# A change to a kernel

A Trainium2 kernel in Tile for eight cores. Each change is traced through the code before it is run; then its result is given, and at the end why.

## The inputs

From the reference program:

~~~python
D_MODEL = 1024
BATCH = 1
SEQ = 512
DEPTH = 1
GRID_W = 64
CTX_LEN = 256
N_BRANCH = 4
MIX_WIDTH = D_MODEL // N_BRANCH
POOL_WINDOWS = (2, 4, 8, 16)
POOL_GROUPS = len(POOL_WINDOWS)
FNET_GROUPS = 4
HYENA_ORDER = 2
HYENA_BANDS = 16
HYENA_POS_DIM = 1 + 2 * HYENA_BANDS
HYENA_FILTER_HIDDEN = 64
HYENA_DECAY_TARGET = 1e-2
HYENA_FAST_DECAY = 0.3
HYENA_SLOW_DECAY = 1.5
HYENA_DECAY_SHIFT = 0.05
SHORT_CONV = 3
NA_HEAD_DIM = 64
NA_HEADS = MIX_WIDTH // NA_HEAD_DIM
NA_WIN_H = 8
NA_WIN_W = 16
FFN_HIDDEN = 2816
EPS = 1e-6
NEG_INF = -1e30
POOL_OFF = 0
FNET_OFF = POOL_OFF + MIX_WIDTH
HYENA_OFF = FNET_OFF + MIX_WIDTH
NA_OFF = HYENA_OFF + 3 * MIX_WIDTH
GATE_OFF = NA_OFF + 3 * MIX_WIDTH
IN_WIDTH = GATE_OFF + N_BRANCH * D_MODEL
kernel_name = 'hybrid_pool_fnet_hyena_natten_dit_block'
~~~

The reference program's inputs, by name, type and shape, before any split over the cores:

~~~text
x: bfloat16 [1, 512, 1024]
c: bfloat16 [1, 1024]
ctx: bfloat16 [1, 256, 1024]
c_ctx: bfloat16 [1024]
w_mod: bfloat16 [1, 1024, 6144]
b_mod: bfloat16 [1, 6144]
norm1_g: bfloat16 [1, 1024]
norm2_g: bfloat16 [1, 1024]
w_in: bfloat16 [1, 1024, 6144]
pool_w: bfloat16 [1, 4, 64, 64]
pool_scale: bfloat16 [1, 256]
hyena_conv_w: bfloat16 [1, 3, 768]
hyena_conv_b: bfloat16 [1, 768]
hyena_filt_w1: bfloat16 [1, 33, 64]
hyena_filt_b1: bfloat16 [1, 64]
hyena_filt_w2: bfloat16 [1, 64, 64]
hyena_filt_b2: bfloat16 [1, 64]
hyena_filt_w3: bfloat16 [1, 64, 1024]
hyena_filt_b3: bfloat16 [1, 1024]
hyena_freq: bfloat16 [1, 64]
hyena_skip: bfloat16 [1, 2, 256]
na_rpb: bfloat16 [1, 4, 15, 31]
w_branch: bfloat16 [1, 4, 256, 1024]
w_out: bfloat16 [1, 1024, 1024]
ffn_w_up: bfloat16 [1, 1024, 5632]
ffn_conv_w: bfloat16 [1, 3, 2816]
ffn_conv_b: bfloat16 [1, 2816]
ffn_w_down: bfloat16 [1, 2816, 1024]
final_norm_g: bfloat16 [1024]
~~~

## The kernel

This version passes the check below. Parts that the changes do not touch are left out, as marked.

~~~python
import math
import ml_dtypes
import numpy as np
import concourse.bass as bass
from concourse import mybir
from concourse.libnrt import CoreAddress, get_dma_mask_from_physical
from concourse.replica_groups import logical_to_physical_core_id
BF = mybir.dt.bfloat16
F32 = mybir.dt.float32
AF = mybir.ActivationFunctionType
OP = mybir.AluOpType
ALL = ("core_a", "core_b", "hbm")
QUAD = ("core_a", "core_b")
D, L, C, EPS = 1024, 512, 256, 1e-6
FH = 2816
def input_shard_spec():
    return {
        "pool_w": (None, QUAD, None, "hbm"),
        "pool_scale": (None, ALL),
        "hyena_skip": (None, None, ALL),
        "na_rpb": (None, QUAD, None, None),
        "w_branch": (None, None, None, ALL),
        "w_out": (None, None, ALL),
        "ffn_w_down": (None, ALL, None),
        "ffn_conv_w": (None, None, ALL),
        "ffn_conv_b": (None, ALL),
    }
def _bf(a):
    return np.ascontiguousarray(np.asarray(a, np.float64).astype(np.float32)).astype(ml_dtypes.bfloat16)
def _f32(a):
    return np.ascontiguousarray(np.asarray(a, np.float64).astype(np.float32))
def _rows(a):
    n = a.shape[0] // 128
    return a.reshape(n, 128, a.shape[1]).transpose(1, 0, 2).reshape(128, -1)
def _tables():
# ... lines 36 to 56 left out
    for gi, w in enumerate(wins):
        P = np.zeros((L, L))
        for o in range(L):
            lo, hi = max(0, o - w // 2), min(L, o - w // 2 + w)
            P[lo:hi, o] = 1.0 / (hi - lo)
            P[o, o] -= 1.0
        pt[gi, :, 0] = P[0:128, 0:128]
# ... lines 64 to 72 left out
    sign = np.tile((-1.0) ** np.arange(128)[None, :, None], (8, 1, 1))
# ... lines 74 to 81 left out
    tabs["mask"] = _f32(np.tile(np.where(ok, 0.0, -1e30)[::-1], (2, 1)))
    tabs["flip"] = _bf(np.kron(np.eye(2), np.eye(64)[::-1]))
    return tabs
def kernel(tc, ins, outs):
    nc = tc.nc
    ET = mybir.EngineType
    with (
        tc.sbuf_pool(name="sb", bufs=1) as sb,
        tc.psum_pool(name="pmm", bufs=6) as pmm,
        tc.psum_pool(name="psc", bufs=1) as psc,
        tc.tile_pool(name="dr", bufs=1, space=bass.MemoryType.DRAM) as dr,
        tc.manual_schedule(engines={ET.PE, ET.Activation, ET.DVE, ET.Pool, ET.SP}),
    ):
        _body(tc, ins, outs, sb, pmm, psc, dr)
def _body(tc, ins, outs, sb, pmm, psc, dr):
    nc = tc.nc
    V, S, G, T = nc.vector, nc.scalar, nc.gpsimd, nc.tensor
    X = mybir.AxisListType.X
# ... lines 100 to 105 left out
    def mm():
        return pmm.tile([128, 512], F32, name="mm")
    def tpt():
        return mm()[:].bitcast(BF)
    def tile(shape, dt, name, tag=None):
        return sb.tile(shape, dt, name=name, tag=tag or name)
    dma = nc.sync.dma_start
    recent = []
    def big(dst, src, after=None):
        i = nc.sync.dma_start(dst, src)
        for d in [after] * (after is not None) + recent[-5:-4]:
            tc.add_manual_dep(
                i.ins, d.ins.name,
                mybir.DependencyInfo(mybir.DependencyClass.Sync, mybir.DependencyReason.DATA),
                reason="bulk loads in flight",
            )
        recent.append(i)
        return i
# ... lines 124 to 139 left out
    PIECES = ((0, 4), (4, 8)), ((0, 4), (4, 6), (6, 8))
    rse = [[tile([128, 8, 32 * (b - a)], BF, f"rse{hf}{a}") for a, b in PIECES[hf]] for hf in range(2)]
    xt = tile([128, 2, 4, 64], BF, "xt")
    xe = [tile([128, 8, 256], BF, f"xe{i}") for i in range(2)]
    ctt = tile([128, 2, 4, 32], BF, "ctt")
    cte = tile([128, 8, 256], BF, "cte")
    wb_in = ins["w_branch"][0]
    bufs = [*xe, mAe, cte, mBe, yPe, yFe, yHe, yNe, *mge, *x1e, *sqe, *x1r, *rse[0], *rse[1]]
    with tc.collective(replica_groups=[list(range(8))], shared_outs=[a[:] for a in bufs], sems=len(bufs) + 2) as cc:
        sems = list(cc.sems)
# ... lines 150 to 207 left out
        V.memset(fe[:], EPS)
        def bcast(dst, src, pat, acq):
            sem = sems.pop(0)
            n = cc.remote_dma_broadcast_einops(dst, src, remote_sem=sem, **pat)
            cc.wait_inc(sem, n, acquire=[acq])
        AG = dict(repeat="R p f -> S p R f")
        YP = dict(repeat="R p s f -> S (R p) s f")
        def warm(n, w=512):
            ps = mm()
            for _ in range(n):
                T.matmul(ps[:, 0:w], ones[:], wsrc[:, 0:w], start=True, stop=True)
# ... lines 219 to 247 left out
        after = V.tensor_copy(xt[:, 1], tv[1][:, :, 0:64])
        bcast(xe[0][:], xt[:, 0].rearrange("p k t -> p (k t)"), AG, xe[0][:])
        psA = mm()
        for j in range(2):
            for k in range(8):
                T.matmul(psA[:, 2 * j:2 * j + 2], wA[:, k, 128 * j:128 * j + 128], cact[:, k, :], start=k == 0, stop=k == 7)
        V.tensor_copy(mA[:], psA[:, 0:4])
        bcast(mAe[:], mA[:], AG, mAe[:])
        bcast(xe[1][:], xt[:, 1].rearrange("p k t -> p (k t)"), AG, xe[1][:])
        S.activation(tiny[:, 1:2], tiny[:, 0:1], AF.Sin)
        for s in range(2):
# ... lines 259 to 277 left out
        def load_gate(b):
            for q in range(2):
                big(Wg[:, 4 * q:4 * q + 4, b, :], win[:, 4 * q:4 * q + 4, bass.ds(pid * 128 + 2048 + 1024 * b, 128)])
        load_gate(0)
        I2P = 1.0 / (2 * math.pi)
        MAGIC = 1.5 * 2.0 ** 23
# ... lines 284 to 286 left out
        def sin_reduce(ps):
            S.activation(yn[:], ps, AF.Identity, bias=magic[:, 0:1])
            V.scalar_tensor_tensor(yn[:], yn[:], MAGIC, ps, OP.subtract, OP.subtract)
# ... lines 290 to 306 left out
        V.tensor_copy(ctt[:, 1], tv[1][:, :, 64:96])
        bcast(cte[:], ctt[:].rearrange("p h k t -> p (h k t)"), AG, cte[:])
        G.memset(h1[64:65, :], 1.0)
        G.memset(h2[64:65, :], 1.0)
# ... lines 311 to 315 left out
        rows = dr.tile([15, 127], BF, name="rows", addr_space="Local")
# ... lines 317 to 327 left out
        for h in range(2):
            dma(bias[64 * h:64 * h + 64], bass.AP(rv.tensor, rv.offset, [[1, 64], [127, 15], [1, 64]]))
        for h, lo in ((0, 0), (1, 64)):
            G.tensor_tensor(
                B2[64 * h:64 * h + 64, lo:lo + 960].rearrange("p (d c) -> p d c", d=15),
                bias[64 * h:64 * h + 64],
                mask[64 * h:64 * h + 64].unsqueeze(1).to_broadcast([64, 15, 64]),
# ... lines 335 to 358 left out
        def load_up(q, s, after=None):
            big(Wup[:, 4 * q:4 * q + 4, 352 * s:352 * s + 352], wup[:, 4 * q:4 * q + 4, bass.ds(pid * 352 + FH * s, 352)], after)
        load_up(0, 1)
        load_up(1, 1)
        MT = ((0, 128), (128, 128), (256, 96))
        hT = tile([128, 8, 512], BF, "hT", "t6")
        hcT = tile([128, 8, 256], BF, "hcT", "t5")
        def shift_scale(dst, src, k, w, eng):
            dv = dst[:, k, :].rearrange("p (r t) -> p r t", r=8)
            if eng is S:
                S.activation(dv, src, AF.Identity, bias=bX[:, k, w:w + 1], scale=aX[:, k, w:w + 1])
            else:
                V.tensor_scalar(dv, src, aX[:, k, w:w + 1], bX[:, k, w:w + 1], OP.mult, OP.add)
        for k in range(8):
            shift_scale(hT, xe[k // 4][:, :, 64 * (k % 4):64 * (k % 4) + 64], k, 0, S if k in (1, 5) else V)
        V.scalar_tensor_tensor(w1f[:], w1b[:], I2P, fqb[0:34], OP.mult, OP.mult)
        for j in range(3):
            V.tensor_scalar(dg[0:96, j, :], ident[0:96, 0:96], pc[0:96, 72 + j:73 + j], None, OP.mult)
        def proj(ps, lo, n):
            for k in range(8):
                T.matmul(ps, W1[:, k, lo:lo + n], hT[:, k, :], start=k == 0, stop=k == 7)
        gt = tile([128, 4, 512], BF, "gt", "t2")
        def gate(b, hf):
            ps = mm()
            hs = slice(256 * hf, 256 * hf + 256)
            for j in range(2):
                for k in range(8):
                    T.matmul(ps[:, 256 * j:256 * j + 256], Wg[:, k, b + j, :], hT[:, k, hs], start=k == 0, stop=k == 7)
                    if j and k == 7:
                        S.activation(gt[:, b:b + 2, hs], ps[:].rearrange("p (j t) -> p j t", j=2), AF.Tanh, scale=0.5)
                    yield
        def step(g, n):
            for _ in range(n):
                next(g)
        psH = mm()
        proj(psH[0:96, :], 0, 96)
        psc0 = psc.tile([128, 2, 512], F32, name="sc")
# ... lines 396 to 399 left out
        V.scalar_tensor_tensor(w2f[:], w2b[:], I2P, fqb[:], OP.mult, OP.mult)
        S.activation(h1[0:64, :], yn[:], AF.Sin, scale=-2 * math.pi)
        psQ = mm()
        proj(psQ[:], 224, 128)
        qT = tile([64, 256], BF, "qT")
        kT = tile([64, 512], BF, "kT")
        psC = mm()
        for i in range(4):
            for j in range(3):
# ... lines 409 to 418 left out
        sin_reduce(psc0[0:64, 1, :])
        S.activation(h2[0:64, :], yn[:], AF.Sin, scale=-2 * math.pi)
        psF0 = mm()
        proj(psF0[:], 96, 128)
        uPF = tile([128, 512], BF, "uPF")
        S.copy(uPF[:], psF0[:])
        psV = mm()
        for i in range(4):
            for k in range(8):
                T.matmul(psV[:, 64 * i:64 * i + 64], hT[:, k, 128 * i:128 * i + 128], W1[:, k, 352:416], start=k == 0, stop=k == 7)
        vn = tile([128, 6, 64], BF, "vn")
        S.copy(vn[:, 0:4, :], psV[:, 0:256].rearrange("p (i c) -> p i c", i=4))
        def ctx_cols(ks, eng):
            for k in ks:
                shift_scale(hcT, cte[:, :, 32 * k:32 * k + 32], k, 1, eng)
        ctx_cols(range(5), V)
        ps3 = mm()
        for i in range(4):
            T.matmul(ps3[:, 128 * i:128 * i + 128], h2[:, 128 * i:128 * i + 128], w3b[:].rearrange("k s c -> k (s c)"), start=True, stop=True)
# ... lines 438 to 440 left out
        hpm = tile([128, 4, 2, 2, 64], BF, "hpm")
        for n, op in enumerate((OP.add, OP.subtract)):
            V.tensor_tensor(hpm[:, :, n, 0].rearrange("p i (o c) -> p i o c", o=2), hr5[:, :, :, 0, :], hr5[:, :, :, 1, :], op)
        hf0 = hr5[0:1, 0, :, 0, :].unsqueeze(1).to_broadcast([1, 2, 2, 32])
        V.tensor_copy(hpm[0:1, 0, :, 0].rearrange("p s (o c) -> p s o c", o=2), hf0)
        V.tensor_scalar(hpm[:, :, :, 1], hpm[:, :, :, 0], sgn, None, OP.mult)
        psM = mm()
        for i in range(4):
            T.matmul(psM[:, 96 * i:96 * i + 96], uPF[:, 128 * i:128 * i + 128], Mx[:], start=True, stop=True)
# ... lines 450 to 453 left out
        ctx_cols(range(5, 8), S)
        S.activation(vm[:, :, 3::2], vm[:, :, 2::2], AF.Copy, scale=sgn)
        def conv_fwd(z):
            psZ = mm()
            for s, tab in enumerate((hA, hB)):
                for ft in range(2):
                    lo = s * 128 + ft * 64
                    for i in range(4):
                        T.matmul(psZ[:, lo:lo + 64], tab[:, i, 128 * ft:128 * ft + 128], z[:, i, :], start=i == 0, stop=i == 3)
            return psZ
        def conv_mul(psZ, o):
            p1 = tile([128, 2, 128], F32, f"p1{o}", "p1")
            p2 = tile([128, 2, 128], F32, f"p2{o}", "p2")
            zv = psZ[:, 0:256].rearrange("p (s f c) -> p s f c", s=2, f=4)
            for a, p in ((0, p1), (1, p2)):
                V.tensor_tensor(p[:].rearrange("p s (f c) -> p s f c", f=4), zv, Kt[:, a, :, 32 * o:32 * o + 32].unsqueeze(1).to_broadcast([128, 2, 4, 32]), OP.mult)
            Y = tile([128, 2, 128], BF, f"Y{o}")
            V.tensor_tensor(Y[:, 0], p1[:, 0], p2[:, 1], OP.add)
            V.tensor_tensor(Y[:, 1], p1[:, 1], p2[:, 0], OP.subtract)
            return Y
        def conv_inv(Y, gate, dst):
            psI = mm()
            for i in range(4):
                for s, tab in enumerate((hA, hB)):
                    for ft in range(2):
                        T.matmul(psI[:, 64 * i:64 * i + 64], tab[:, ft, 128 * i:128 * i + 128], Y[:, s, 64 * ft:64 * ft + 64], start=s == 0 and ft == 0, stop=s == 1 and ft == 1)
            V.tensor_tensor(zt[:], psI[:, 0:256].rearrange("p (i h c) -> p i h c", i=4, h=2), gate, OP.mult)
            V.tensor_tensor(dst, zt[:, :, 0], zt[:, :, 1], OP.add)
        zt = tile([128, 4, 2, 32], F32, "zt")
        psZ = conv_fwd(uz[:].rearrange("p i h c -> p i (h c)"))
        psP = mm()
        for j in range(4):
            blocks = [(j, 0 if j == 0 else (2 if j == 3 else 1))]
            if j > 0:
                blocks.append((j - 1, 3))
            if j < 3:
                blocks.append((j + 1, 4))
            for n, (i, b) in enumerate(blocks):
                T.matmul(psP[0:32, 128 * j:128 * j + 128], vm[:, i, 0], ptab[:, b, :], start=n == 0, stop=n == len(blocks) - 1)
        psn = mm()
        ha5 = ha[:].rearrange("p (i o d c) -> p i d o c", i=4, o=2, d=2)
        for i in range(4):
            for d in range(2):
                T.matmul(psn[:, 0:64], ones[:], ha5[:, i, d], start=i == 0 and d == 0, stop=i == 3 and d == 1)
        nm = tile([128, 2, 32], F32, "nm")
        rn = tile([128, 2, 32], F32, "rn")
        V.tensor_scalar(nm[:], psn[:, 0:64].rearrange("p (o c) -> p o c", o=2), EPS, None, OP.add)
        tap = tile([1, 2, 64], BF, "tap")
        V.tensor_tensor(tap[:].rearrange("p h (o c) -> p h o c", o=2), skb[:].unsqueeze(1).to_broadcast([1, 2, 2, 32]), nm[0:1].unsqueeze(1).to_broadcast([1, 2, 2, 32]), OP.mult)
        psK = mm()
        for s in (1, 0):
            for ft in range(2):
                lo = 256 * s + 128 * ft
                for i in range(4):
                    T.matmul(psK[:, lo:lo + 128], kCS[:, s, i, 128 * ft:128 * ft + 128], hpm[:, i, s].rearrange("p h c -> p (h c)"), start=i == 0, stop=s == 1 and i == 3)
                if s == 0:
                    T.matmul(psK[:, lo:lo + 128], ones[0:1, :], tap[:].rearrange("p h c -> p (h c)"), start=False, stop=True)
        V.reciprocal(rn[:], nm[:])
        xg = tile([128, 4, 2, 2, 32], F32, "xg")
# ... lines 513 to 516 left out
        Y = conv_mul(psZ, 0)
        psX = mm()
        for k in range(8):
            T.matmul(psX[0:64, 0:256], W1[:, k, 288:352], hcT[:, k, :], start=k == 0, stop=k == 7)
# ... lines 521 to 527 left out
        S.copy(psf[:], psv[:])
        S.activation(yP[:], psP[0:32, :], AF.Identity, scale=psf[:, 0:1])
        bcast(yPe[:], yP[:].rearrange_multi_partition("(p s) f -> p s f", s=2), YP, yPe[:])
        S.activation(tiny[:, 1:2], tiny[:, 0:1], AF.Exp)
        z1 = tile([128, 4, 2, 32], BF, "z1")
        z2 = tile([128, 4, 32], BF, "z2")
        PT = tile([128, 6, 256], BF, "PT")
        def scores(t):
            sc = psc.tile([128, 2, 512], F32, name="sc")
            T.matmul(sc[:, 0, :], qT[:, 128 * t:128 * t + 128], kT[:], start=True, stop=False)
            T.matmul(sc[:, 0, :], flip[:], B2[:, bass.ds(hinv * 256 + (3 - 2 * t) * 64, 512)], start=False, stop=True)
            T.matmul(sc[:, 1, 0:256], qT[:, 128 * t:128 * t + 128], kcT[:], start=True, stop=True)
            scf = sc[:].rearrange("p b n -> p (b n)")[:, 0:768]
            nmx = tile([128, 1], F32, f"nmx{t}")
            V.tensor_reduce(nmx[:], scf, X, OP.max, negate=True)
            Pb = tile([128, 768], BF, f"Pb{t}")
            sm = tile([128, 1], F32, f"sm{t}")
            S.activation(Pb[:], scf, AF.Exp, bias=nmx[:, 0:1], accum_out=sm[:])
            return Pb, sm
        def soft(t, Pb, sm):
            V.reciprocal(sm[:], sm[:])
            V.tensor_scalar(Pb[:], Pb[:], sm[:, 0:1], None, OP.mult)
        def turn(t, Pb, eng):
            tp = tpt()
            for i in range(6):
                T.transpose(tp[:, 128 * i:128 * i + 128], Pb[:, 128 * i:128 * i + 128], ident[:])
            (S.copy if eng is S else V.tensor_copy)(PT[:, :, 128 * t:128 * t + 128], tp[:, 0:768].rearrange("p (i q) -> p i q", i=6))
        Pb0, sm0 = scores(0)
        g = gate(0, 0)
# ... lines 557 to 562 left out
        Y = conv_mul(psZ, 1)
        Pb1, sm1 = scores(1)
        psF = mm()
        for j in range(2):
            for n, (tab, lo) in enumerate(((fC, 2), (fS, 4))):
                for i in range(4):
                    T.matmul(psF[:, 64 * j:64 * j + 64], tab[:, i, 128 * j:128 * j + 128], vm[:, i, lo:lo + 2].rearrange("p h c -> p (h c)"), start=n == 0 and i == 0, stop=n == 1 and i == 3)
        yf = tile([128, 4, 32], BF, "yf")
        S.copy(yf[:].rearrange("p (h j) c -> p h j c", h=2), psF[:, 0:128].rearrange("p (j h c) -> p h j c", j=2, h=2))
# ... lines 572 to 579 left out
        S.copy(yF[:], tpf[0:32, 0:512])
        bcast(yFe[:], yF[:].rearrange_multi_partition("(p s) f -> p s f", s=2), YP, yFe[:])
        step(g, 6)
        turn(1, Pb1, V)
# ... lines 584 to 586 left out
        S.copy(yH[:], tph[0:32, 0:512])
        bcast(yHe[:], yH[:].rearrange_multi_partition("(p s) f -> p s f", s=2), YP, yHe[:])
        step(g, 2)
        psO = mm()
        for i in range(6):
            T.matmul(psO[0:64, 0:256], vn[:, i, :], PT[:, i, :], start=i == 0, stop=i == 5)
        after = V.tensor_copy(yN[:], psO[0:64, 0:256])
        bcast(yNe[:], yN[:].rearrange_multi_partition("(p s) f -> p s f", s=4), YP, yNe[:])
        wout = tile([128, 8, 128], BF, "wout")
        for q in range(2):
            big(wout[:, 4 * q:4 * q + 4, :], ins["w_out"][0].rearrange("(k p) n -> p k n", p=128)[:, 4 * q:4 * q + 4, :], after)
        mbt = [tile([128, 4, 256], BF, f"mbt{hf}", ("t9", "t11")[hf]) for hf in range(2)]
        msum = [tile([128, 256], BF, f"msum{hf}") for hf in range(2)]
        def branch(hf, bs):
            hs = slice(256 * hf, 256 * hf + 256)
            pss = mm()
            for b in bs:
                ps = pss[:, 256 * (b - bs[0]):256 * (b - bs[0]) + 256]
                if b < 3:
                    ye = (yPe, yFe, yHe)[b]
                    for s in range(2):
                        T.matmul(ps, wbr[:, b, s, :], ye[:, s, hs], start=s == 0, stop=s == 1)
                else:
                    for s in range(4):
                        T.matmul(ps, wna[:, hf, s, :], yNe[:, s, :], start=s == 0, stop=s == 3)
            n = len(bs)
            m = mbt[hf]
            V.scalar_tensor_tensor(m[:, bs[0]:bs[0] + n, :], gt[:, bs[0]:bs[0] + n, hs], 1.0, pss[:, 0:256 * n].rearrange("p (b t) -> p b t", b=n), OP.add, OP.mult)
            if n == 2:
                V.tensor_tensor(msum[hf][:], m[:, 0, :], m[:, 1, :], OP.add)
            elif bs[0] == 2:
                V.tensor_tensor(msum[hf][:], msum[hf][:], m[:, 2, :], OP.add)
            else:
                V.tensor_tensor(mg[hf][:], msum[hf][:], m[:, 3, :], OP.add)
        branch(0, (0, 1))
        tpx = tpt()
        for i in range(4):
            T.transpose(tpx[:, 128 * i:128 * i + 128], xoc[:, i, :], ident[:])
        for m, (lo, n) in enumerate(MT):
            T.transpose(tpx[0:n, 512 + 4 * m:516 + 4 * m], prc[:, lo:lo + n], ident[0:4, 0:4])
        xoT = tile([128, 512], F32, "xoT")
        S.copy(xoT[:], tpx[:, 0:512])
        cw = tile([128, 3, 4], F32, "cw")
        V.memset(cw[:], 0.0)
        for m, (lo, n) in enumerate(MT):
            V.tensor_copy(cw[0:n, m, :], tpx[0:n, 512 + 4 * m:516 + 4 * m])
        psB = mm()
        for j in range(4):
            for k in range(8):
                T.matmul(psB[:, j:j + 1], wB[:, k, 128 * j:128 * j + 128], cact[:, k, 0:1], start=k == 0, stop=k == 7)
        V.tensor_copy(mB[:], psB[:, 0:4])
        bcast(mBe[:], mB[:], AG, mBe[:])
        def share_merged(hf):
            bcast(mge[hf][:], mg[hf][:], AG, mge[hf][:])
        modB = tile([128, 32], F32, "modB")
        sh2 = tile([128, 8], BF, "sh2")
        a2 = tile([128, 8], F32, "a2")
        g1h = tile([128, 8], F32, "g1h")
        g1o = tile([128, 1], F32, "g1o")
        a2o = tile([128, 1], F32, "a2o")
        ga2 = tile([128, 1], F32, "ga2")
        xoa = tile([128, 512], F32, "xoa", "t12")
        UT = [(352 + lo, n) for lo, n in MT] + [(lo, n) for lo, n in MT]
        def mod_b():
            after = V.tensor_tensor(modB[:], mBe[:].rearrange("p r j -> p (r j)"), bm[:, 16:48], OP.add)
            V.tensor_copy(sh2[:], modB[:, 8:16])
            V.tensor_copy(x1e[0][:, :, 256], modB[:, 8:16])
            V.scalar_tensor_tensor(a2[:], modB[:, 16:24], 1.0, n2, OP.add, OP.mult)
            V.tensor_scalar(a2[:], a2[:], 32.0, None, OP.mult)
            V.tensor_scalar(g1h[:], modB[:, 0:8], 0.5, None, OP.mult)
            V.tensor_copy(g1o[:], g1h[:, bass.ds(pid, 1)])
            V.tensor_copy(a2o[:], a2[:, bass.ds(pid, 1)])
            V.tensor_tensor(ga2[:], g1o[:], a2o[:], OP.mult)
            V.tensor_scalar(xoa[:], xoT[:], a2o[:, 0:1], None, OP.mult)
            load_up(0, 0, after)
            load_up(1, 0)
        def residual(hf):
            ps = mm()
            hs = slice(256 * hf, 256 * hf + 256)
            for k in range(8):
                T.matmul(ps[:, 0:256], wout[:, k, :], mge[hf][:, k, :], start=k == 0, stop=k == 7)
            V.scalar_tensor_tensor(xs[hf][:], ps[:, 0:256], ga2[:, 0:1], xoa[:, hs], OP.mult, OP.add)
            dst = x1e[hf][:, :, 0:256]
            bcast(dst, xs[hf][:], AG, dst)
            V.scalar_tensor_tensor(x1b[hf][:], ps[:, 0:256], g1o[:, 0:1], xoT[:, hs], OP.mult, OP.add)
            sqx = tile([128, 256], BF, f"sqx{hf}")
            V.tensor_tensor(sqx[:], x1b[hf][:], x1b[hf][:], OP.mult)
            return ps, sqx
        def squares(hf, ps, sqx):
            for t in range(2):
                T.matmul(ps[:, 256 + t:257 + t], sqx[:, 128 * t:128 * t + 128], ones[:, 0:1], start=True, stop=True)
            (V.tensor_copy if hf else S.copy)(sq1[hf][:], ps[:, 256:258])
            bcast(sqe[hf][:], sq1[hf][:], AG, sqe[hf][:])
        def own_x1(hf):
            src = x1b[hf][:].rearrange("p (s t) -> p s t", s=8)
            bcast(x1r[hf][:], src, dict(rearrange="R p S f -> S p R f"), x1r[hf][:])
        psb = []
        def shift_up(ms):
            if not psb:
                psb.append(mm())
            for m in ms:
                lo, n = UT[m]
                for k in range(8):
                    T.matmul(psb[0][0:n, m:m + 1], Wup[:, k, lo:lo + n], sh2[:, k:k + 1], start=k == 0, stop=k == 7)
        branch(0, (2,))
        g = gate(0, 1)
        step(g, 3)
        branch(0, (3,))
        share_merged(0)
        step(g, 13)
        mod_b()
        branch(1, (0, 1))
        g = gate(2, 1)
        step(g, 6)
        p0, sqx0 = residual(0)
        step(g, 10)
        branch(1, (2,))
        branch(1, (3,))
        squares(0, p0, sqx0)
        share_merged(1)
        S.activation(tiny[:, 1:2], tiny[:, 0:1], AF.Silu)
        shift_up(range(3))
        fb = tile([128, 6], F32, "fb")
        V.memset(fb[:], 0.0)
        for lo, n in ((0, 128), (2, 96)):
            w = 2 if n == 128 else 1
            V.tensor_copy(fb[0:n, lo:lo + w], psb[0][0:n, lo:lo + w])
        cb = tile([128, 3], F32, "cb")
        V.tensor_reduce(cb[:], cw[:, :, 0:3], X, OP.add)
        V.tensor_tensor(cb[:], cb[:], fb[:, 0:3], OP.mult)
        V.tensor_tensor(cb[:], cb[:], cw[:, :, 3], OP.add)
        gp = tile([128, 3, 514], BF, "gp", "t3")
        for e in (0, 513):
            V.tensor_scalar(gp[:, :, e], fb[:, 0:3], -1.0, None, OP.mult)
        r2 = tile([128, 512], F32, "r2", "t13")
        act = tile([128, 3, 512], BF, "act", "t4")
        sg = tile([128, 3, 512], BF, "sg", "t5")
        cu = tile([128, 6, 512], BF, "cu", "t7")
        ct = tile([128, 3, 512], BF, "ct", "t8")
        rc = tile([128, 2, 2], F32, "rc")
        rd = tile([128, 2, 128], BF, "rd")
        def rstd(hf):
            V.tensor_reduce(rc[:, hf], sqe[hf][:].rearrange("p r t -> p t r"), X, OP.add)
            done = V.tensor_scalar(rc[:, hf], rc[:, hf], D * EPS, None, OP.add)
            G.tensor_tensor(rc[:, hf], rc[:, hf], mhalf[:].to_broadcast([128, 2]), OP.pow)
            return done
        def rdiag(hf):
            V.tensor_tensor(rd[:], ident[:].unsqueeze(1).to_broadcast([128, 2, 128]), rc[:, hf].unsqueeze(2).to_broadcast([128, 2, 128]), OP.mult)
        def rspread(hf):
            ps = mm()
            hs = slice(256 * hf, 256 * hf + 256)
            T.matmul(ps[:, 256:512], ones[:], rd[:].rearrange("p t c -> p (t c)"), start=True, stop=True)
            S.copy(r2[:, hs], ps[:, 256:512])
        def up(hf, m):
            lo, n = UT[m]
            ps = mm()
            w = 256 + (hf == 0 and m >= 3)
            for k in range(8):
                T.matmul(ps[0:n, 0:w], Wup[:, k, lo:lo + n], x1e[hf][:, k, 0:w], start=k == 0, stop=k == 7)
            return ps
        def span(hf):
            return ((0, 254), (256, 512))[hf]
        def g_norm(hf, m, ps):
            n = UT[m][1]
            hs = slice(256 * hf, 256 * hf + 256)
            a, b = span(hf)
            V.tensor_tensor(gp[0:n, m, 1 + hs.start:1 + hs.stop], ps[0:n, 0:256], r2[0:n, hs], OP.mult)
            S.activation(cu[0:n, m, a:b], gp[0:n, m, a:b], AF.Copy, scale=cw[0:n, m, 0:1])
            S.activation(ct[0:n, m, a:b], gp[0:n, m, a + 2:b + 2], AF.Copy, scale=cw[0:n, m, 2:3])
        def g_conv(hf, m):
            n = UT[m][1]
            a, b = span(hf)
            c1 = cu[0:n, m, a:b]
            V.scalar_tensor_tensor(c1, gp[0:n, m, a + 1:b + 1], cw[0:n, m, 1:2], c1, OP.mult, OP.add)
            V.tensor_tensor(c1, c1, ct[0:n, m, a:b], OP.add)
        def silu(hf, m):
            n = UT[m][1]
            a, b = span(hf)
            S.activation(sg[0:n, m, a:b], cu[0:n, m, a:b], AF.Silu, bias=cb[0:n, m:m + 1])
        def after_u(hf, m, ps):
            n = UT[m][1]
            hs = slice(256 * hf, 256 * hf + 256)
            V.tensor_tensor(cu[0:n, m, hs], ps[0:n, 0:256], r2[0:n, hs], OP.mult)
            if hf == 0:
                V.tensor_copy(fb[0:n, m:m + 1], ps[0:n, 256:257])
        def glu_pool(m, a, b):
            n = UT[m][1]
            u = cu[0:n, 3 + m, a:b]
            G.tensor_tensor(u, u, fb[0:n, 3 + m:4 + m].to_broadcast([n, b - a]), OP.add)
            G.tensor_tensor(act[0:n, m, a:b], u, sg[0:n, m, a:b], OP.mult)
        def glu(m, a, b):
            n = UT[m][1]
            V.scalar_tensor_tensor(act[0:n, m, a:b], cu[0:n, 3 + m, a:b], fb[0:n, 3 + m:4 + m], sg[0:n, m, a:b], OP.add, OP.mult)
        g0 = [up(0, 0)]
        after = rstd(0)
        Wdn = tile([128, 3, 1024], BF, "Wdn", "t1")
        for m, (lo, n) in enumerate(MT):
            big(Wdn[0:n, m, :], ins["ffn_w_down"][0, lo:lo + n, :], after)
        g0 += [up(0, 1)]
        rdiag(0)
        g0 += [up(0, 2)]
        rspread(0)
        e0 = tile([128, 3, 2], F32, "e0")
        e1 = tile([128, 3, 2], F32, "e1")
        e2 = tile([128, 3, 2], F32, "e2")
        se = tile([128, 3, 2], F32, "se")
        ue = tile([128, 3, 2], F32, "ue")
        def tap(dst, k):
            V.tensor_tensor(dst[:], gp[:, :, 254 + k:256 + k], cw[:, :, k:k + 1].to_broadcast([128, 3, 2]), OP.mult)
        def edge_own():
            tap(e0, 0)
            tap(e1, 1)
            V.tensor_tensor(e0[:], e0[:], e1[:], OP.add)
            V.tensor_tensor(e0[:], e0[:], cb[:].unsqueeze(2).to_broadcast([128, 3, 2]), OP.add)
        def edge_next():
            tap(e2, 2)
            V.tensor_tensor(e0[:], e0[:], e2[:], OP.add)
            S.activation(se[:], e0[:], AF.Silu)
        V.memset(gp[96:128, 2, 254:258], 0.0)
        V.memset(cu[96:128, 5, 254:256], 0.0)
        g_norm(0, 0, g0[0])
        g_norm(0, 1, g0[1])
        p1, sqx1 = residual(1)
        u0 = [up(0, 3)]
        g_norm(0, 2, g0[2])
        g_conv(0, 0)
        silu(0, 0)
        u0 += [up(0, 4)]
        squares(1, p1, sqx1)
        own_x1(0)
        own_x1(1)
        g_conv(0, 1)
        silu(0, 1)
        rstd(1)
        after_u(0, 3, u0[0])
        edge_own()
        u0 += [up(0, 5)]
        rdiag(1)
        g_conv(0, 2)
        g1 = [up(1, 0), up(1, 1)]
        rspread(1)
        silu(0, 2)
        g_norm(1, 0, g1[0])
        after_u(0, 4, u0[1])
        g_norm(1, 1, g1[1])
        after_u(0, 5, u0[2])
        g1 += [up(1, 2)]
        for m in range(3):
            glu_pool(m, 0, 254)
        V.tensor_tensor(ue[:], cu[:, 3:6, 254:256], fb[:, 3:6].unsqueeze(2).to_broadcast([128, 3, 2]), OP.add)
        g_norm(1, 2, g1[2])
        edge_next()
        g_conv(1, 0)
        silu(1, 0)
        V.tensor_tensor(act[:, :, 254:256], ue[:], se[:], OP.mult)
        u1 = [up(1, 3), up(1, 4), up(1, 5)]
        after_u(1, 3, u1[0])
        glu_pool(0, 256, 512)
        g_conv(1, 1)
        silu(1, 1)
        after_u(1, 4, u1[1])
        glu_pool(1, 256, 512)
        g_conv(1, 2)
        silu(1, 2)
        rsb = tile([128, 2, 8, 8, 32], BF, "rsb", "t6")
        def down(hf):
            hs = slice(256 * hf, 256 * hf + 256)
            for q in range(4):
                pss = [mm(), mm()] if hf else [mm()] * 2
                for j in range(2):
                    dt = 2 * q + j
                    for m, (lo, n) in enumerate(MT):
                        T.matmul(pss[j][:, 256 * j:256 * j + 256], Wdn[0:n, m, 128 * dt:128 * dt + 128], act[0:n, m, hs], start=m == 0, stop=m == 2)
                for j in range(2):
                    dt = 2 * q + j
                    src = pss[j][:, 256 * j:256 * j + 256].rearrange("p (s t) -> p s t", s=8)
                    if j and q or not hf and q < 3:
                        S.activation(rsb[:, hf, :, dt, :], src, AF.Copy, scale=modB[:, 24 + dt:25 + dt])
                    else:
                        V.tensor_scalar(rsb[:, hf, :, dt, :], src, modB[:, 24 + dt:25 + dt], None, OP.mult)
                for i, (a, b) in enumerate(PIECES[hf]):
                    if b == 2 * q + 2:
                        src = rsb[:, hf, :, a:b, :].rearrange("p s j t -> p s (j t)")
                        bcast(rse[hf][i][:], src, dict(rearrange="R p S f -> S p R f"), rse[hf][i][:])
        after_u(1, 5, u1[2])
        glu(2, 256, 512)
        down(0)
        S.activation(tiny[:, 1:2], tiny[:, 0:1], AF.Sqrt)
        down(1)
        xf = [tile([128, 2, 128], BF, f"xf{i}") for i in range(2)]
        sq2 = [tile([128, 8, 32, 4], BF, f"sq2{i}") for i in range(2)]
        r3 = [tile([128, 2], F32, f"r3{i}") for i in range(2)]
        pss = [[mm() for _ in PIECES[hf]] for hf in range(2)]
        pqo = [mm() for _ in range(4)]
        pq, po = pqo[0::2], pqo[1::2]
        fgb = fg.rearrange("p (q j) -> p j q", j=2).unsqueeze(2).to_broadcast([128, 2, 32, 4])
        def perm(a):
            return a[:].rearrange("p j (t q) -> p j t q", q=4)
        def total(hf, i):
            a, b = PIECES[hf][i]
            ps = pss[hf][i][:, 32 * a:32 * b]
            T.matmul(ps, ident[:], x1r[hf][:, a:b, :].rearrange("p r t -> p (r t)"), start=True, stop=False)
            for r in range(8):
                T.matmul(ps, ident[:], rse[hf][i][:, r, :], start=False, stop=r == 7)
        def square(hf, i):
            a, b = PIECES[hf][i]
            ps = pss[hf][i]
            S.activation(sq2[hf][:, a:b].rearrange("p d t q -> p (d t) q"), ps[:, 32 * a:32 * b].unsqueeze(2).to_broadcast([128, 32 * (b - a), 4]), AF.Square)
        def scale(hf, i):
            a, b = PIECES[hf][i]
            ps = pss[hf][i]
            qs = slice(a // 2, b // 2)
            V.tensor_tensor(perm(xf[hf])[:, :, :, qs], ps[:, 0:256].rearrange("p (q j t) -> p j t q", q=4, j=2)[:, :, :, qs], fgb[:, :, :, qs], OP.mult)
        def sq_sum(hf, i):
            for d in range(*PIECES[hf][i]):
                T.matmul(pq[hf][:, 0:1], sq2[hf][:, d].rearrange("p t q -> p (t q)"), ones[:, 0:1], start=d == 0, stop=d == 7)
        def finish(hf):
            for j in range(2):
                T.matmul(po[hf][:, 128 * j:128 * j + 128], xf[hf][:, j], ident[:], start=True, stop=True)
            S.activation(r3[hf][:, 1:2], pq[hf][:, 0:1], AF.Sqrt, scale=1.0 / D, bias=fe[:, 0:1])
            V.reciprocal(r3[hf][:, 1:2], r3[hf][:, 1:2])
            V.tensor_scalar(oge[hf][:, 0], po[hf][:, 0:256], r3[hf][:, 1:2], None, OP.mult)
        oge = mge
        for i in range(2):
            total(0, i)
            square(0, i)
            scale(0, i)
        total(1, 0)
        sq_sum(0, 0)
        total(1, 1)
        sq_sum(0, 1)
        square(1, 0)
        scale(1, 0)
        finish(0)
        square(1, 1)
        scale(1, 1)
        total(1, 2)
        square(1, 2)
        scale(1, 2)
        for i in range(3):
            sq_sum(1, i)
        finish(1)
        rows = [out[0, 256 * hf:256 * hf + 256].rearrange("(r t) (q f) -> (t q) r f", r=8, q=4) for hf in range(2)]
        for hf in range(2):
            dma(rows[hf][:, 0], oge[hf][:, 0])
        osem = [sems.pop(), sems.pop()]
        for arm in tc.SwitchCoreId([mybir.EngineType.Pool], n=128):
            r = arm.logical % 8
            root = logical_to_physical_core_id(arm.logical - r, 0)
            def engines(k):
                return get_dma_mask_from_physical(logical_to_physical_core_id(arm.logical - r + k, 0), root)
            for hf in range(2):
                if r:
                    to = CoreAddress.from_physical(root)
                    cc.remote_dma(oge[hf][:, r], oge[hf][:, 0], remote_sem=osem[hf], pid=to.pnc, routing_id=to.rid, dma_engine_mask=engines(r))
                else:
                    cc.wait_inc(osem[hf], sum(engines(k).bit_count() for k in range(1, 8)), acquire=[oge[hf][:]])
    for hf in range(2):
        dma(rows[hf][:, 1:8], oge[hf][:, 1:8])
~~~

## The check

Each version is built for the chip and then run in the instruction-level simulator with its race detector on. The run must end, and the outputs must be finite and agree with the reference within bounds. A version can fail by a data race, a semaphore race, a deadlock, NaN or inf, wrong values, a read of memory that it has not written, or a refusal by the build. The simulator fills memory that was never written with NaN and refuses most reads of bytes that still belong to an earlier tile. Tile gives a tile its slot at its first write; tiles of one tag take their slots in the order in which the code first writes them, while other ready work may be reordered; a deadlock over slots is found when the kernel is built. The race detector takes semaphore waits and drains, with what follows from them, as order. Queue order serves between TensorE's matmuls and transposes, except in the row-tile case below; on another engine it does not order a compute instruction's write after an earlier compute instruction's read, whatever the distance. It also counts as data races, when nothing orders them, two engines on one PSUM bank and 32-partition quadrant, reads included; two matmuls from different row tiles of one tiling mode into one bank and quadrant; and two Pool instructions in which different Q7 cores both read or both write the same 16 partitions, the cores being counted from each operand's start partition. A wait on an engine's compute instruction covers its earlier compute instructions. Most reads of SBUF or PSUM bytes last written under another tensor's name are refused, padding included.

## Change 1, to the kernel above

~~~diff
--- before.py
+++ after.py
@@ -786,6 +786,26 @@
         rdiag(0)
         g0 += [up(0, 2)]
         rspread(0)
+        rsb = tile([128, 2, 8, 8, 32], BF, "rsb", "t6")
+        dps = {}
+        def down(hf, q):
+            hs = slice(256 * hf, 256 * hf + 256)
+            dps[hf, q] = pss = [mm(), mm()] if hf else [mm()] * 2
+            for j in range(2):
+                dt = 2 * q + j
+                for m, (lo, n) in enumerate(MT):
+                    T.matmul(pss[j][:, 256 * j:256 * j + 256], Wdn[0:n, m, 128 * dt:128 * dt + 128], act[0:n, m, hs], start=m == 0, stop=m == 2)
+        def down_out(hf, q, j, eng):
+            dt = 2 * q + j
+            src = dps[hf, q][j][:, 256 * j:256 * j + 256].rearrange("p (s t) -> p s t", s=8)
+            if eng is S:
+                S.activation(rsb[:, hf, :, dt, :], src, AF.Copy, scale=modB[:, 24 + dt:25 + dt])
+            else:
+                V.tensor_scalar(rsb[:, hf, :, dt, :], src, modB[:, 24 + dt:25 + dt], None, OP.mult)
+        def down_share(hf, i):
+            a, b = PIECES[hf][i]
+            src = rsb[:, hf, :, a:b, :].rearrange("p s j t -> p s (j t)")
+            bcast(rse[hf][i][:], src, dict(rearrange="R p S f -> S p R f"), rse[hf][i][:])
         e0 = tile([128, 3, 2], F32, "e0")
         e1 = tile([128, 3, 2], F32, "e1")
         e2 = tile([128, 3, 2], F32, "e2")
@@ -843,36 +863,35 @@
         after_u(1, 3, u1[0])
         glu_pool(0, 256, 512)
         g_conv(1, 1)
-        silu(1, 1)
+        down(0, 0)
         after_u(1, 4, u1[1])
         glu_pool(1, 256, 512)
         g_conv(1, 2)
+        down_out(0, 0, 0, S)
+        down_out(0, 0, 1, S)
+        down(0, 1)
+        silu(1, 1)
         silu(1, 2)
-        rsb = tile([128, 2, 8, 8, 32], BF, "rsb", "t6")
-        def down(hf):
-            hs = slice(256 * hf, 256 * hf + 256)
-            for q in range(4):
-                pss = [mm(), mm()] if hf else [mm()] * 2
-                for j in range(2):
-                    dt = 2 * q + j
-                    for m, (lo, n) in enumerate(MT):
-                        T.matmul(pss[j][:, 256 * j:256 * j + 256], Wdn[0:n, m, 128 * dt:128 * dt + 128], act[0:n, m, hs], start=m == 0, stop=m == 2)
-                for j in range(2):
-                    dt = 2 * q + j
-                    src = pss[j][:, 256 * j:256 * j + 256].rearrange("p (s t) -> p s t", s=8)
-                    if j and q or not hf and q < 3:
-                        S.activation(rsb[:, hf, :, dt, :], src, AF.Copy, scale=modB[:, 24 + dt:25 + dt])
-                    else:
-                        V.tensor_scalar(rsb[:, hf, :, dt, :], src, modB[:, 24 + dt:25 + dt], None, OP.mult)
-                for i, (a, b) in enumerate(PIECES[hf]):
-                    if b == 2 * q + 2:
-                        src = rsb[:, hf, :, a:b, :].rearrange("p s j t -> p s (j t)")
-                        bcast(rse[hf][i][:], src, dict(rearrange="R p S f -> S p R f"), rse[hf][i][:])
+        down(0, 2)
+        down_out(0, 1, 0, S)
         after_u(1, 5, u1[2])
+        down_out(0, 1, 1, V)
+        down_out(0, 2, 0, S)
         glu(2, 256, 512)
-        down(0)
+        down_share(0, 0)
+        down(0, 3)
+        down_out(0, 2, 1, V)
+        down_out(0, 3, 0, V)
+        down_out(0, 3, 1, S)
+        down_share(0, 1)
         S.activation(tiny[:, 1:2], tiny[:, 0:1], AF.Sqrt)
-        down(1)
+        for q in range(4):
+            down(1, q)
+            down_out(1, q, 0, V)
+            down_out(1, q, 1, S if q else V)
+            for i, (a, b) in enumerate(PIECES[1]):
+                if b == 2 * q + 2:
+                    down_share(1, i)
         xf = [tile([128, 2, 128], BF, f"xf{i}") for i in range(2)]
         sq2 = [tile([128, 8, 32, 4], BF, f"sq2{i}") for i in range(2)]
         r3 = [tile([128, 2], F32, f"r3{i}") for i in range(2)]
~~~

### Trace

1. Hunks in order.
 - Hunk 1 (after `rspread(0)`): moves `rsb` (tag `t6`) up and adds the dict `dps`. The old `down(hf)` is split into `down(hf, q)` (matmuls into `mm` PSUM tiles), `down_out(hf, q, j, eng)` (PSUM to `rsb`) and `down_share(hf, i)` (broadcast to `rse`, one semaphore each).
 - Hunk 2a: `silu(1, 1)` leaves its place after `g_conv(1, 1)`; `down(0, 0)` stands there.
 - Hunk 2b: after `g_conv(1, 2)` come two `down_out(0, 0, ...)` on ScalarE, `down(0, 1)`, then `silu(1, 1)` and `silu(1, 2)`.
 - Hunk 2c: `down(0, 2)`, `after_u(1, 5, ...)`, `glu(2, 256, 512)`, the remaining half-0 evacuations and two `down_share` calls are interleaved.
 - Hunk 2d: half 1 becomes a loop over q.

2. Names in hunk 1. `Wdn`, `MT`, `act`, `modB`, `PIECES`, `rse` and `bcast` exist before the new definitions are called. The local `pss` is bound inside `down`. `eng is S` compares with the single binding `S = nc.scalar`. No call with the old signature remains. This closes.

3. Slot of `rsb`. The slot comes at the first write, now `down_out(0, 0, 0, S)`. The printed earlier tile of `t6` is `hT`, whose last printed reader is `gate(2, 1)`, finished by `step(g, 6)` and `step(g, 10)` before `squares(0, p0, sqx0)`. All lines from there on are printed and none makes another `t6` tile. The tag's order of first writes is unchanged, so no cycle arises here.

4. PSUM slots, six in `pmm`. After `g_norm(1, 2, g1[2])` all g and first-half u tiles have been read.
 - `u1` makes three live. `after_u(1, 3, ...)` leaves two, and `down(0, 0)` makes three.
 - `after_u(1, 4, ...)` leaves `u1[2]` and d00; the two `down_out(0, 0, ...)` free d00. `down(0, 1)` makes two and `down(0, 2)` three.
 - `after_u(1, 5, ...)` and the `down_out(0, 1, ...)` pair leave d02; `down(0, 3)` makes two.
 - Half 1 adds two per q, each pair read before the next pair. The peak is three, or two pairs if reuse is counted loosely.
 Every reader whose release is needed precedes the new first write in the code, so the slots do not deadlock.

5. Does a split evacuation make two engines meet on one bank? For half 0, `[mm()] * 2` puts j = 0 and j = 1 in one bank. `down_out(0, 1, 0, S)` and `down_out(0, 1, 1, V)` read it from two engines. The accesses are to one PSUM tensor, and Tile serializes any same-bank pair of two engines within a tensor, reads included. The Trainium skill's PSUM page makes concurrent reads a collision, and that serialization is what keeps them apart. For q = 3 the same holds with V then S. In half 1 each j has its own tile. No conflict remains.

6. Operands of the early `down(0, q)`. It reads `act[0:n, m, 0:256]`. Columns 0:254 come from `glu_pool(m, 0, 254)` for m = 0, 1, 2, and columns 254:256 from `V.tensor_tensor(act[:, :, 254:256], ue[:], se[:], OP.mult)`. Both precede `down(0, 0)`. `Wdn` was loaded rows 0:n for each m. All bytes are written first.

7. Shares. `PIECES[0]` is (0, 4), (4, 8). `down_share(0, 0)` needs dt 0 to 3, written by `down_out` for q = 0 and 1, all above it; dt 4, already written there, is outside its slice. `down_share(0, 1)` needs dt 4 to 7, from q = 2 and 3, all above it. For half 1, b = 4, 6, 8 match q = 1, 2, 3. Five broadcasts pop five semaphores in the old order, each with its own `wait_inc`. Semaphore use is unchanged.

8. The moved `silu(1, 1)`. It is `S.activation(sg[0:n, m, a:b], cu[0:n, m, a:b], AF.Silu, ...)` with `span(1)` = (256, 512), so it writes `sg[0:128, 1, 256:512]`. Its own input, `cu[:, 1, 256:512]`, comes from `g_conv(1, 1)` and is ready. Who reads its output? `glu_pool(1, 256, 512)` does: `G.tensor_tensor(act[0:n, m, a:b], u, sg[0:n, m, a:b], OP.mult)`. The new order is:
 - `g_conv(1, 1)`, `down(0, 0)`, `after_u(1, 4, ...)`
 - `glu_pool(1, 256, 512)`, which reads `sg[:, 1, 256:512]`
 - `g_conv(1, 2)`, `down_out(0, 0, 0, S)`, `down_out(0, 0, 1, S)`, `down(0, 1)`
 - `silu(1, 1)`, which writes `sg[:, 1, 256:512]`
 The reader now stands before the writer.

9. Can an earlier write supply those bytes? The writes to `sg` before that point are `silu(0, 0)`, `silu(0, 1)` and `silu(0, 2)`, each over columns 0:254, and `silu(1, 0)` over `sg[:, 0, 256:512]`. The seam columns go through `se`, not `sg`. There is no memset of `sg`. So `sg[:, 1, 256:512]` has no writer under its name before the read.

10. Could Pool run late enough to see the value anyway? Tile builds its dependencies from the accesses as traced: the Pool multiply comes first, so the later `silu(1, 1)` is a write after a read and must wait for that multiply. The two are ordered, in the wrong direction, on every schedule. It is therefore not an unordered race.

11. What do the bytes hold? `sg` has tag `t5`, as `hcT` does (`[128, 8, 256]` bf16, 4096 bytes per partition). `sg` is 3 × 512 × 2 = 3072 bytes. Row m = 1, columns 256:512 are bytes 1024 + 512 = 1536 to 2048. In `hcT` that is k = 3, written by `ctx_cols(range(5), V)`. If no unseen `t5` tile lies between, the bytes were last written under `hcT`; in either case not under `sg`. A read of them is refused.

12. The other moves. `silu(1, 2)` follows `g_conv(1, 2)` and precedes `glu(2, 256, 512)`, its only reader; `after_u(1, 5, ...)` precedes that `glu` too. `glu_pool(0, 256, 512)` follows `silu(1, 0)`. `down(1, q)` follows all three half-1 products. Only row 1 is affected.

13. Weighing. Slots, banks, shares and semaphores hold up. The certain fault is the Pool product in `glu_pool(1, 256, 512)`, which reads `sg[:, 1, 256:512]` ahead of its only writer. The simulator should stop at that read, before the wrong `act` can reach `down(1, q)` and an output. Forecast: a read of bytes never written as `sg`.

Verdict before the run: it reads memory that it has not written, or goes out of bounds (chance of passing: 2 in 100).

### Result

The version read memory that it had not written, or went out of bounds.

~~~text
concourse.bass_interp.WorkerFailure: Worker process crashed during simulation: 1 (exit code 1), 2 (exit code 1), 3 (exit code 1), 4 (exit code 1), 5 (exit code 1), 6 (exit code 1), 7 (exit code 1), 8 (exit code 1)
Worker 1 raised RuntimeError: Attempt to read data for sbuf tensor sg_1040 (id: 159) accessed memory that's potentially conflicting with
- hcT_390 (line 111, id: 102)
(The other workers' errors are in this exception's `raised`, and on stderr.)
~~~

## Trying a fix

Step 8 found this fault: `glu_pool(1, 256, 512)` reads `sg` row 1 before `silu(1, 1)` writes it. The message's `sg_1040` and `hcT_390` are the `t5` tiles of step 11. The repair puts `silu(1, 1)` back ahead of that Pool product; the rest of the change stays.

~~~diff
--- before.py
+++ after.py
@@ -866,4 +866,5 @@
         down(0, 0)
         after_u(1, 4, u1[1])
+        silu(1, 1)
         glu_pool(1, 256, 512)
         g_conv(1, 2)
@@ -871,5 +872,4 @@
         down_out(0, 0, 1, S)
         down(0, 1)
-        silu(1, 1)
         silu(1, 2)
         down(0, 2)
~~~

`sg[:, 1, 256:512]` now has its writer before its only reader, and `cu` row 1 is finished by `g_conv(1, 1)` before that writer. ScalarE then evacuates the first down tile after this silu, which needs nothing later, so no cycle arises. At most four `mm` tiles of six are live. The remaining risk is a second fault in the split evacuation or in the early first write of `rsb`, but both count out clean. Chance of passing: 90 in 100.

The patched version passed the check.

The run confirms that write before read clears the refusal; the patched version was not run on a chip. The patch cures the fault. It gives up running the two `down_out(0, 0, ...)` ahead of `silu(1, 1)` on ScalarE. Moving `glu_pool(1, 256, 512)` below the late `silu(1, 1)` would keep that order. "At most four `mm` tiles of six are live" holds from `u1` through the `down` calls, but not at every earlier point: five are live at `rspread(1)`.

## Why change 1 failed

The deciding rule is the check's: most reads of SBUF or PSUM bytes last written under another tensor's name are refused, this Pool product's read of `sg` among them. Tile takes its dependencies in code order, so a write placed below its reader waits for that read and cannot supply it. Before the change, `silu(1, 1)` stood directly after `g_conv(1, 1)` and above the Pool product. A chip, not run, would be harmed: by the code, the product would take old `hcT` values into `act`, and `down(1, q)` would spread them.

The trace in hindsight. The forecast before the first run was right. Steps 8 and 9 decided it and hold. The message settles step 11's condition "if no unseen `t5` tile lies between". Step 3 rests partly on left-out lines for other `t6` tiles; the patched version keeps the earlier first write of `rsb` and passes, so that write causes no failure. Step 4's "The peak is three, or two pairs" holds on recount for the stretch that it covers.

To carry over. When a write is moved later in a Tile kernel, find every reader of the bytes that it writes, including readers on another engine, and check that each one that needs the new value still stands below the write.
